# A change to a kernel

A Trainium2 kernel in raw Bass. Each change is traced through the code before it is run; then its result is given, and at the end why.

## The inputs

From the reference program:

~~~python
D_MODEL = 1024
BATCH = 1
SEQ = 512
DEPTH = 1
D_MIX = D_MODEL
GLA_WIDTH = D_MIX // 2
GLA_HEADS = 4
GLA_DK = GLA_WIDTH // 2 // GLA_HEADS
GLA_DV = GLA_WIDTH // GLA_HEADS
GLA_RANK = 16
GLA_TAU = 16.0
GLA_CHUNK = 64
DSA_WIDTH = D_MIX - GLA_WIDTH
DSA_HEADS = 8
DSA_DH = DSA_WIDTH // DSA_HEADS
DSA_PATTERN = ((128, 1), (512, 4), (2048, 16))
DSA_BLOCK = 128
REL_BUCKETS = 32
REL_MAX_DIST = 2048
D_FF = 4 * D_MODEL
EPS = 1e-6
NEG = -1e30
IN_SPLITS = (
    GLA_HEADS * GLA_DK,
    GLA_HEADS * GLA_DK,
    GLA_WIDTH,
    GLA_WIDTH,
    GLA_RANK,
    DSA_WIDTH,
    DSA_WIDTH,
    DSA_WIDTH,
)
D_IN = sum(IN_SPLITS)
SB_HEADS = 8
SB_HEAD_DIM = 64
SB_WIDTH = SB_HEADS * SB_HEAD_DIM
Q_BLOCK = 128
HG_HEADS = 4
HG_KEY_DIM = 128
HG_VAL_DIM = 128
HG_KEY_WIDTH = HG_HEADS * HG_KEY_DIM
HG_WIDTH = HG_HEADS * HG_VAL_DIM
HG_CHUNK = 64
MIX_WIDTH = SB_WIDTH + HG_WIDTH
FFN_HIDDEN = -(-8 * D_MODEL // (3 * 256)) * 256
IN_WIDTH = sum(IN_SIZES)
def setup_inputs(seed=0):
    out = dict(first_inputs(seed))
    for name, value in second_inputs(seed + 1).items():
        if name != "x":
            out[name + "_2"] = value
    return out
def setup_inputs(seed=0):
    import zlib
    import numpy as np
    out = dict(_drawn_inputs(seed))
    spreads = {}
    factors = {'gla_norm_g': 5.605,
     'rel_bias': 4.231,
     'mlp_norm_g': 2.961,
     'norm1_g_2': 4.21,
     'q_norm_g_2': 28.356,
     'k_norm_g_2': 27.544,
     'lb_table_2': 3.498,
     'hg_norm_g_2': 8.0,
     'norm2_g_2': 13.297}
    for name, (base, spread) in spreads.items():
        noise = np.random.default_rng([zlib.crc32(name.encode()), seed]).standard_normal(out[name].shape)
        drawn = base * np.exp(spread * noise) if base else spread * noise
        out[name] = __import__('jax').numpy.asarray(drawn.astype(out[name].dtype))
    for name, factor in factors.items():
        out[name] = (out[name] * factor).astype(out[name].dtype)
    return out
~~~

## The kernel

This version passes the check below. Parts that the changes do not touch are left out, as marked.

~~~python
import math
from contextlib import ExitStack
import numpy as np
import concourse.bass as bass
from concourse import mybir
F32 = mybir.dt.float32
F32R = mybir.dt.float32r
U8 = mybir.dt.uint8
ALU = mybir.AluOpType
ACT = mybir.ActivationFunctionType
P = 128
S = 512
D = 1024
# ... lines 14 to 39 left out
    def sig(self, *key, by=1):
        name = NAMED.get(key[0], key[0])
        if name not in self.sems:
            self.sems[name] = [self.new(name), 0, self]
        s = self.sems[name]
        assert s[2] is self and key not in self.at, key
        s[1] += by
        self.at[key] = (s[0], s[1])
        return s[0], by
    def wait_ge(self, *keys):
        for key in keys:
            sem, value = self.at[key]
            if self.seen.get(id(sem), 0) < value:
                self.e.wait_ge(sem, value)
                self.seen[id(sem)] = value
# ... lines 55 to 66 left out
        self.g, self.u, self.c, self.i, self.st = g, u, c, i, st
# ... lines 68 to 70 left out
class Plan:
    def __init__(self):
        units = []
        def add(st, name, lo, hi, kt, cols, k0=0):
# ... lines 75 to 105 left out
        for u, (st, name, i, kt, cols, k0) in enumerate(units):
# ... lines 107 to 113 left out
        turn = []
# ... lines 115 to 117 left out
        for u, (st, name, i, kt, cols, k0) in enumerate(units):
# ... lines 119 to 146 left out
    def start(self, st):
        return self.stage[st][0].v0
# ... lines 149 to 161 left out
def build_program(nc, A, out):
    with ExitStack() as ctx:
        plan = Plan()
        at, sems = {}, {}
        def new_sem(name):
# ... lines 167 to 178 stand in the diff
            return [sb(f"{name}{i}", S) for i in range(n)]
        sm = sb("small", 184)
# ... lines 181 to 183 left out
        first_in = nc.alloc_sbuf_tensor_at("gains_hT", [P, 64 + 8 * S], F32, offset=gains_at)[:, :]
# ... lines 185 to 187 left out
        WH = [sb(f"WH{i}", PIECE, F32R) for i in range(HL)]
        WL = [sb(f"WL{i}", PIECE, F32R) for i in range(HL)]
# ... lines 190 to 197 stand in the diff
        assert mark % PAGE == 0
        top[0] = mark + 46 * PAGE
# ... lines 200 to 206 left out
        cu_f = nc.alloc_sbuf_tensor_at("cu_f", [P, 10 * P + 3 * S], F32, offset=mark + 8 * PAGE)[:, :]
# ... lines 208 to 210 left out
        RAW += [nc.alloc_sbuf_tensor_at(f"RAW{i}", [P, PIECE], F32, offset=mark + (8 + 2 * i) * PAGE)[:, :]
                for i in range(RAWS, EARLY)]
        temps = top[0]
        gx_, gb_, gt_ = two("gX", 5), two("gB", 4), two("gT")
# ... lines 215 to 226 left out
        zb, eb2, wT, hs = two("zb", 3) + sq[0:1], two("eb"), two("wT"), two("hs")
# ... lines 228 to 236 left out
        hn = sq + two("hn", 1)
# ... lines 238 to 246 left out
        assert all(x % PAGE == 0 for x in (sb_end_at, hq_at))
        top[0] = mark
# ... lines 249 to 254 stand in the diff
        stat = [sm[:, 4 * i:4 * i + 4] for i in range(32)]
        m_, ea, eb_, lb, olb = (sm[:, 128 + 4 * i:132 + 4 * i] for i in range(5))
        operands = {}
        for st in plan.stage:
# ... lines 259 to 264 left out
            elif st[0] == "f2":
                operands[st] = (AH1, AL1, ("f1", st[1]))
            elif st[0] == "dn":
                operands[st] = (AH2, AL2, ("gu", st[1]))
            elif st[0] == "f1":
                operands[st] = (NH, NL, "n_mlp")
            elif st[0] == "gu":
# ... lines 272 to 289 left out
        def high(p):
# ... lines 291 to 300 left out
        def bank_of(*key):
            return FB[fb["bank"][key]]
# ... lines 303 to 314 left out
        def head_time(c, hh, step):
            return gla_time(c, 14 + 8 * hh + step)
        def h_time(i, late=0.0):
            return T_H + 0.1 + R3 * (i + 2) + late
        def dil_done(hp):
            return T_A1 + R1 * (4 * hp + 6) + 0.9
        def mixed2_done(k):
            return max(plan.start("br0") - 6.2 + k, h_time(8 * (k - 4) + 16, 1.9) if k >= 4 else 0)
# ... lines 323 to 325 left out
            return (2.6, 4.1, 8.1, 12.1)[p - HL] if p < ADDED else plan.used[p - HL] + 0.1
        def low_time(p):
# ... lines 328 to 334 stand in the diff
            return max(t.v1, ready[operands[t.st][2]]) + more
        def calm(t, more):
            base = due(t)
            if t.st in ("hq", "hf", "hg"):
# ... lines 339 to 344 left out
        def qk_time(t, more):
            return qk_start[t.i + (4 if t.st == "kS" else 0)] + more
        def up_time(t, more):
            return max(due(t, 2.0), due(plan.stage[t.st][t.i - 1], 9.2)) + more
        def square_time(ph, k):
            st = {"mlp": "wo1", "second": ("f2", 3), "ffn": "wo2"}[ph]
            return plan.stage[st][k].v1 + 2.0
        def tensor():
# ... lines 353 to 358 left out
            def products():
                for t, k, part in plan.order():
# ... lines 361 to 382 left out
                    if part == 0:
# ... lines 384 to 387 left out
                        pe.wait_ge(high(p), hi(x, k0 + k))
# ... lines 389 to 401 left out
                    elif t.c == t.sets - 1 and (k in last_k or whole):
                        mm.then_inc(*pe.sig("product", "block", t.u, k))
# ... lines 404 to 411 stand in the diff
                bank2, free2 = take("mean", "scaled")
                pe.wait_ge(("square_sum", "second", 7), *free)
                e.matmul(bank, ones1k, acc, start=True, stop=True).then_inc(*pe.sig("mean", "second"))
                pe.wait_ge(("square_sum_2", 7), *free2)
                e.matmul(bank2, ones1k, acc2, start=True, stop=True).then_inc(*pe.sig("mean", "scaled"))
            def columns(ph, time):
                yield time
                bank, free = take("columns", ph)
                pe.wait_ge(("scale", ph), *free)
                for j in range(NT):
                    mm = e.transpose(bank[:, j:j + 1], rs[0:1, j * P:(j + 1) * P], ident[0:1, 0:1])
                mm.then_inc(*pe.sig("columns", ph))
# ... lines 424 to 429 left out
            def low_rank():
                yield plan.stage["vG"][3].v1 + 6
                bank, free = take("low_rank")
                pe.wait_ge(("const",), ("low_rank_rows", 3), *free)
# ... lines 434 to 436 left out
            def gla(c):
# ... lines 438 to 455 left out
                for hh in range(2):
                    pe.wait_ge(("gla_x", c, 64, 1), *banks[hh][1])
# ... lines 458 to 465 left out
                for hh in range(2):
# ... lines 467 to 469 left out
                    pe.wait_ge(("gla_x", c, 128, 1), *free)
# ... lines 471 to 475 left out
                    pe.wait_ge(("gla_x", c, 256, 1), *free)
# ... lines 477 to 480 left out
                for hh in range(2):
                    h = 2 * c + hh
                    yield head_time(c, hh, 0)
                    pe.wait_ge(("gla_keep", c, hh, 64), ("gla_far", c, hh), *evacuated("vG"))
# ... lines 485 to 494 stand in the diff
                       (2, 2 * P, 2 * P, P), (2, far[2][0], 3 * P, P), (3, 3 * P, 3 * P, P)]
                for n, (j, a0, t0, w) in enumerate(seq):
# ... lines 497 to 499 left out
            def attention(name, T, R, q, apart, qs, ks, vs, zbuf, wbuf, q_key, k_key, v_keys, fence):
                for s in range(NA + 3):
# ... lines 502 to 520 left out
                    if 2 <= s <= NA + 1:
                        hp, i = ORDER[s - 2]
                        for p in range(2):
# ... lines 524 to 527 left out
                            for j in range(i + 1):
                                mm = e.transpose(bank[:, j * P:(j + 1) * P], z[:, j * P:(j + 1) * P], ident)
# ... lines 530 to 539 left out
                                     ks[64 * p:64 * p + 64, hp, 0:n], start=True, stop=True).then_inc(*pe.sig(name + "_z", s, p))
            def qk_means(st):
# ... lines 542 to 549 stand in the diff
                    bank, free = take("hg_prod", i)
                    if n == 0:
# ... lines 552 to 563 left out
                    if n == 1:
                        yield h_time(i, 1.5)
# ... lines 566 to 577 left out
            def turns():
                yield T_H + 0.3
                for j in (1, 3):
                    bank, free = take("turn", j)
                    pe.wait_ge(*evacuated("vH"), *free)
                    e.matmul(bank, turn, vH[:, j, :], start=True, stop=True).then_inc(*pe.sig("turn", j))
            def hgrn_sums():
                for h in range(4):
                    yield h_time(8 * h + 9, 1.7)
# ... lines 587 to 596 stand in the diff
                attention("dil", T_A1, R1, 0.57, False, qD, kD, vD, zs, pT, lambda hp: freed(plan.stage["qD"][hp]),
                          lambda hp: freed(plan.stage["kD"][hp]), evacuated("vD"), [("gla_end",)]),
                mean("mlp", mean_time["mlp"]), mean_second(), columns("second", T_DS + 26), qk_means("qS"), qk_means("kS"),
                attention("stick", T_A2, R2, 1.68, True, qS, kS, vS, zb, wT, lambda hp: ("qk", "qS", hp),
                          lambda hp: ("qk", "kS", hp), evacuated("vS"), [("qk", "kS", 3)]),
                hgrn(), turns(), hgrn_sums(), mean("ffn", mean_time["ffn"]))
        def root_act(key, ms, y, *waits, unit=1.0):
            act.wait_ge(("eps",), *waits)
            act.e.activation(y, ms, ACT.Ln, bias=eps_col, scale=unit).then_inc(*act.sig("act_root", key))
            act.wait_ge(("act_root", key))
            act.e.activation(y, y, ACT.Exp, scale=-0.5).then_inc(*act.sig("root", key))
        def root_square(key, y, a, *waits):
            dve.wait_ge(("root", key), *waits)
            dve.e.tensor_tensor(a, y, y, ALU.mult).then_inc(*dve.sig("dve_root", key, 0))
        def root_better(key, ms, a, unit=1.0):
            dve.wait_ge(("dve_root", key, 0))
            dve.e.scalar_tensor_tensor(a, ms, EPS / unit, a, ALU.add, ALU.mult).then_inc(*dve.sig("dve_root", key, 1))
            dve.wait_ge(("dve_root", key, 1))
            dve.e.tensor_scalar(a, a, -0.5 * unit, 1.5, ALU.mult, ALU.add).then_inc(*dve.sig("dve_root", key, 2))
# ... lines 616 to 618 left out
        def sigmoid_act(key, x, e_, *waits):
            act.wait_ge(*waits)
# ... lines 621 to 625 left out
        def sigmoid_dve(key, x, e_):
            dve.wait_ge(("sigmoid_a", key, 2))
            dve.e.scalar_tensor_tensor(e_, x, 0.0, e_, ALU.min, ALU.subtract).then_inc(*dve.sig("sigmoid_v", key))
# ... lines 629 to 634 stand in the diff
            e = act.e
            def prologue():
                yield -30.0
                e.preload_act_table_set("natural_log_exp_and_others")
                e.dma_start(first_in, A["xT"][:, 0:64 + S]).then_inc(*act.sig("x0", by=16))
                for i in (1, 2, 4, 6):
                    e.dma_start(hT[:, i, :], x_src[:, i, :]).then_inc(*act.sig(f"x{i}", by=16))
                for k in range(1, 8):
                    yield -19.0 + k
                    if k == 6:
                        e.dma_start(cf, A["c_f32"]).then_inc(*act.sig("const", by=16))
                    act.wait_ge(*x_in(0), *x_in(k))
                    e.activation(NH[:, k, :], hT[:, k, :], ACT.Copy, scale=g_attn[:, k:k + 1]).then_inc(*act.sig(*hi("n_attn", k)))
                for k in range(8):
                    yield first_square(k)
                    square("attn", k, acc if k == 0 else sq[k % 2], 1.0,
                           x_in(k) + ([("square_sum", "attn", k - 2)] if k > 2 else []))
            def square(ph, k, to, scale, waits):
                act.wait_ge(*waits)
                name = "square_2" if ph == "scaled" else "square"
                e.activation(to, hT[:, k, :], ACT.Square, scale=scale).then_inc(*act.sig(name, ph, k))
            def splits():
                for p, (u, k, m) in enumerate(plan.pieces):
                    if p in loaded:
                        continue
                    yield split_time(p)
                    n = m * plan.units[u][4]
                    act.wait_ge((f"raw{raw_slot[p]}", p))
                    if p >= HL:
                        u0, k0, m0 = plan.pieces[p - HL]
                        act.wait_ge(("product", "block", u0, k0 + m0 - 1))
                    e.activation(WH[p % HL][:, 0:n], RAW[raw_slot[p]][:, 0:n], ACT.Copy).then_inc(*act.sig("high", p))
            def negated():
                for p, (u, k, m) in enumerate(plan.pieces):
                    if p >= ADDED:
                        yield split_time(p) + (8.0 if p in loaded else 1.5)
                        n = m * plan.units[u][4]
# ... lines 672 to 678 stand in the diff
                yield T_DS + 0.1
                root_act("second", bank_of("mean", "second"), acc, ("mean", "second"))
                yield T_DS + 4.0
                root_act("scaled", sq[1], rs, ("second_mean",))
            def columns(ph, time):
                yield time + 0.1
                act.wait_ge(("columns", ph))
                e.activation(rcol, bank_of("columns", ph)[:, 0:NT], ACT.Copy).then_inc(*act.sig("scale_columns", ph))
                give(("columns", ph), ("scale_columns", ph))
            def natural(st, v, ph):
                for t in plan.stage[st]:
# ... lines 690 to 694 left out
                    o = e.activation(v[:, j, c * UC:(c + 1) * UC], bank[:, 0:UC], ACT.Copy, scale=rcol[:, j:j + 1])
# ... lines 696 to 701 left out
            def sigmoid1(st, t, x, e_, *waits):
                yield calm(t, 2.0)
                sigmoid_act((st, t.i), x, e_, freed(t), *waits)
# ... lines 705 to 708 left out
            def gla(c):
                gp, ee, B64, B128 = gb_
                B256 = gp
                qd, ki, x64, x256, x128_ = gx_
                d0, d1 = gt_
# ... lines 714 to 717 left out
                e.activation(gp, bank_of("gla_gate", c), ACT.Identity, bias=gate_b[:, c:c + 1]).then_inc(*act.sig("gla_a", c, 0))
                give(("gla_gate", c), ("gla_a", c, 0))
                act.wait_ge(("gla_a", c, 0))
                e.activation(ee, gp, ACT.Abs).then_inc(*act.sig("gla_a", c, 1))
                act.wait_ge(("gla_a", c, 1))
                e.activation(ee, ee, ACT.Exp, scale=-1.0).then_inc(*act.sig("gla_a", c, 2))
                act.wait_ge(("gla_a", c, 2))
                e.activation(ee, ee, ACT.Ln, bias=1.0).then_inc(*act.sig("gla_a", c, 3))
# ... lines 726 to 736 left out
                for hh in range(2):
# ... lines 738 to 742 left out
                    b = bank_of("gla_128", c, hh)
                    e.activation(AT[hh][:, 512:640], b[:, 0:P], ACT.Copy)
                    e.activation(AT[hh][:, 1152:1280], b[:, P:2 * P], ACT.Copy).then_inc(*act.sig("gla_near", c, hh))
                    give(("gla_128", c, hh), ("gla_near", c, hh))
                    act.wait_ge(("gla_256", c, hh))
                    e.activation(AT[hh][:, 640:1152], bank_of("gla_256", c, hh), ACT.Copy).then_inc(*act.sig("gla_far", c, hh))
                    give(("gla_256", c, hh), ("gla_far", c, hh))
                for hh in range(2):
                    h = 2 * c + hh
                    yield head_time(c, hh, 1)
                    act.wait_ge(("gla_sum", h))
# ... lines 754 to 761 stand in the diff
                e.activation(NH[:, k, :], (mixed if st == "mixed" else mixed2)[:, k, :], ACT.Copy).then_inc(*act.sig(*hi(st, k)))
            def dilated():
                for s in range(NA + 3):
                    if 2 <= s <= NA + 1:
# ... lines 766 to 768 left out
                        for p in range(2):
# ... lines 770 to 772 left out
                            e.activation(pT[p][:, 0:n], FB[2 + p][:, 0:n], ACT.Copy).then_inc(*act.sig("dil_w", s - 2, p))
# ... lines 774 to 781 left out
            def stick():
                q = 1.68
                for s in range(NA + 3):
                    if 1 <= s <= NA + 1:
                        yield T_A2 + R2 * s + q + 0.05
                    if 2 <= s <= NA + 1:
                        hp, i = ORDER[s - 2]
                        n = (i + 1) * P
                        for p in range(2):
# ... lines 791 to 793 left out
                            e.activation(wT[p][:, 0:n], FB[2 + p][:, 0:n], ACT.Copy).then_inc(*act.sig("stick_w", s - 2, p))
# ... lines 795 to 802 left out
                    if s < NA:
# ... lines 804 to 806 left out
                        for p in range(2):
                            ee = eb2[p][:, 0:n]
                            act.wait_ge(("stick_abs", s, p))
                            e.activation(ee, ee, ACT.Exp).then_inc(*act.sig("stick_e", s, p))
                        for p in range(2):
                            ee = eb2[p][:, 0:n]
                            act.wait_ge(("stick_e", s, p))
                            e.activation(ee, ee, ACT.Ln, bias=1.0).then_inc(*act.sig("stick_l", s, p))
            def operand_row(ph, name, k, time, gain, waits):
                yield time
                act.wait_ge(*waits)
                e.activation(NH[:, k, :], hT[:, k, :], ACT.Copy, scale=gain[:, k:k + 1]).then_inc(*act.sig(*hi(name, k)))
            def squares(ph):
                for k in range(8):
# ... lines 821 to 824 left out
                    if ph == "second":
                        yield square_time(ph, k) + 0.5
                        back = [("acc2_free",)] if k == 0 else [("square_sum", ph, k)] if k == 1 else [("square_sum_2", k - 2)]
                        if k >= 1:
                            act.wait_ge(("square_sum", ph, k))
                        square("scaled", k, acc2 if k == 0 else sq[k % 2], g_fin[:, k:k + 1], [("h", ph, k), *back])
            def relu2(g):
                def one_(t):
# ... lines 833 to 837 left out
                    e.activation(AH1[:, t.i, :], f, ACT.Copy).then_inc(*act.sig(*hi(("f1", g), t.i)))
                return [one_(t) for t in plan.stage["f1", g]]
# ... lines 840 to 845 left out
            def qk_norm(st):
                def one_(t):
                    u, o = t.i % 2, (qS if st == "qS" else kS)[:, t.i, :]
                    back = [("qk", st, t.i - 2)] if t.i >= 2 else [("qk", "qS", t.i + 2)] if st == "kS" else second_end
# ... lines 850 to 855 stand in the diff
            def hg_f():
                def one_(t):
# ... lines 858 to 865 left out
            def hgrn():
                def local(key, m, B, d, waits):
                    act.wait_ge(*waits)
# ... lines 869 to 888 left out
                def copies():
                    for h in range(4):
# ... lines 891 to 899 left out
                        e.activation(a[:, 1152:1280], b[:, P:2 * P], ACT.Copy).then_inc(*act.sig("hg_near", h))
                        give(("hg_128", h), ("hg_near", h))
                        act.wait_ge(("hg_256", h))
                        e.activation(a[:, 640:1152], bank_of("hg_256", h), ACT.Copy).then_inc(*act.sig("hg_far", h))
                        give(("hg_256", h), ("hg_far", h))
                def keys():
                    for h in range(4):
                        yield T_H + 0.6 if h == 0 else h_time(8 * h - 3, 1.2)
                        act.wait_ge(("hk", h), *(stick_end if h == 0 else [("hg_prod", 8 * h - 8)]))
                        odd = hk[:, h, :].rearrange("p (c w t) -> p c w t", c=2, w=2)[:, :, 1, ::-1]
                        e.activation(hkr.rearrange("p (c t) -> p c t", c=2), odd, ACT.Copy).then_inc(*act.sig("keys_turned", h))
                def turns():
                    yield T_H + 1.5
                    for j in (1, 3):
                        act.wait_ge(("turn", j))
                        e.activation(vH[:, j, :], bank_of("turn", j), ACT.Copy).then_inc(*act.sig("values_turned", j))
                        give(("turn", j), ("values_turned", j))
                def norms():
                    for h in range(4):
                        yield h_time(8 * h + 10, 1.7)
                        act.wait_ge(("hg_sum", h))
# ... lines 921 to 926 stand in the diff
            def gate_sigmoids():
                def one_(t):
                    u, h = t.i % 2, (t.i - 6) // 3
                    yield due(t, 2.0)
                    back = stick_end if t.i < 4 else [("gate", "hg", 3)] if t.i < 6 else [("hg_x", 8 * h + 7, 1), ("hg_prod", 8 * h)]
# ... lines 932 to 935 left out
            def gated():
                for t in plan.stage["br1"]:
                    yield t.v1 + 1.3
                    act.wait_ge(("mixed_gl", t.i), ("hg_out", 3))
                    e.activation(mh[:, t.i, :], gate[t.i], ACT.Copy).then_inc(*act.sig(*hi("gated", t.i)))
            def swiglu(g):
                def gate(t):
                    u = 2 * ((t.i // 2) % 3)
                    yield due(t, 2.0)
                    sigmoid_act((("gu", g), t.i), ft2[u], ft2[u + 1], freed(t))
                    yield due(t, 7.0)
                    sigmoid_exp((("gu", g), t.i), ft2[u + 1])
                def up(t):
                    k = (t.i // 2) % 8
                    yield up_time(t, 1.0)
# ... lines 951 to 957 stand in the diff
            streams += [mixed_split("mixed", k, T_A1 - 2.0 + 0.2 * k, [("gla_out", k), ("product", "block", plan.last_unit("vD"), k)])
                        for k in range(4)]
            streams += [dilated()]
            streams += [mixed_split("mixed", k, dil_done(k - 4), [("dil_out", k - 4)]) for k in range(4, 8)]
            streams += [squares("mlp")]
            streams += [operand_row("mlp", "n_mlp", k, square_time("mlp", k), g_mlp, [("h", "mlp", k), part_end("wo0")])
                        for k in range(4)]
            streams += [operand_row("mlp", "n_mlp", k, plan.start(("f1", 0)) + 1.0 + 0.1 * k, g_mlp,
                                    [("h", "mlp", k), ("product", "block", plan.last_unit("wo1"), k - 4)]) for k in range(4, 8)]
            streams += [root("mlp", mean_time["mlp"])]
            for g in range(4):
                streams += relu2(g)
            streams += [operand_row("second", "n_second", k, square_time("second", k), g_fn,
                                    [("h", "second", k), ("gain_product",), part_end(("f1", 3))]) for k in range(8)]
            streams += [squares("second"), root_second(), columns("second", T_DS + 26), lower_bound()]
# ... lines 973 to 997 left out
        def vector():
            e = dve.e
            def prologue():
                yield -29.0
                e.memset(eps_col, EPS).then_inc(*dve.sig("eps"))
                yield -20.5
                dve.wait_ge(*x_in(0))
                e.tensor_scalar(NH[:, 0, :], hT[:, 0, :], g_attn[:, 0:1], None, ALU.mult).then_inc(*dve.sig("first_row"))
                at[hi("n_attn", 0)] = at["first_row",]
                for k in range(8):
                    yield -18.9 + k if k else -20.4
                    row("attn", "n_attn", k, g_attn, x_in(k))
            def early_low():
                for p in range(ADDED):
# ... lines 1012 to 1014 left out
                    dve.wait_ge(("high", p), (f"raw{raw_slot[p]}", p))
                    e.tensor_tensor(WL[p % HL][:, 0:n], RAW[raw_slot[p]][:, 0:n], WH[p % HL][:, 0:n].bitcast(F32),
                                    ALU.subtract).then_inc(*dve.sig("low_first", p))
            def row(ph, name, k, gain, waits):
                dve.wait_ge(hi(name, k), *waits)
                e.scalar_tensor_tensor(NL[:, k, :], hT[:, k, :], gain[:, k:k + 1], NH[:, k, :].bitcast(F32), ALU.mult,
                                       ALU.subtract).then_inc(*dve.sig(*lo(name, k)))
            def operand_row(ph, name, k, time, gain, waits):
                yield time + 0.1
                row(ph, name, k, gain, waits)
            def sums(ph):
                for k in range(8):
                    yield first_square(k) + 0.05 if ph == "attn" else square_time(ph, k) + 0.35
                    if k:
                        dve.wait_ge(("square", ph, k), ("square", ph, 0) if k == 1 else ("square_sum", ph, k - 1))
                        e.tensor_tensor(acc, acc, sq[k % 2], ALU.add).then_inc(*dve.sig("square_sum", ph, k))
                    else:
                        at["square_sum", ph, 0] = at["square", ph, 0]
                    if ph == "second":
                        yield square_time(ph, k) + 0.55
                        if k:
                            dve.wait_ge(("square_2", "scaled", k), ("square_2", "scaled", 0) if k == 1 else ("square_sum_2", k - 1))
                            e.tensor_tensor(acc2, acc2, sq[k % 2], ALU.add).then_inc(*dve.sig("square_sum_2", k))
                        else:
# ... lines 1039 to 1044 stand in the diff
                root_better(key, bank_of(*bank), sq[0])
                give(bank, ("dve_root", key, 1))
                yield time + 3
                root_last(key, rs, sq[0])
                at["scale", ph] = at["dve_root", key, 3]
            def root_second():
                yield T_DS + 1
                root_square("second", acc, sq[0])
                yield T_DS + 2
                root_better("second", bank_of("mean", "second"), sq[0])
                give(("mean", "second"), ("dve_root", "second", 1))
                yield T_DS + 3
                root_last("second", acc, sq[0])
                dve.wait_ge(("dve_root", "second", 3))
                e.tensor_tensor(sq[1], acc, acc, ALU.mult).then_inc(*dve.sig("second_square"))
                dve.wait_ge(("second_square",), ("mean", "scaled"))
                e.tensor_tensor(sq[1], bank_of("mean", "scaled"), sq[1], ALU.mult).then_inc(*dve.sig("second_mean"))
                give(("mean", "scaled"), ("second_mean",))
# ... lines 1063 to 1069 left out
                e.tensor_tensor(rs, rs, acc, ALU.mult).then_inc(*dve.sig("scale", "second"))
# ... lines 1071 to 1075 left out
            def bands():
                for half, n in enumerate(BAND):
                    yield 24.7 + half
                    dve.wait_ge(("band", half))
                    e.tensor_copy(rows[half][:, 0:n], bank_of("band", half)[0:8, 0:n]).then_inc(*dve.sig("band_rows", half))
                    give(("band", half), ("band_rows", half))
            def low_rank():
                yield plan.stage["vG"][3].v1 + 6.1
                dve.wait_ge(("low_rank",))
                e.tensor_copy(glT, bank_of("low_rank")[0:16, :]).then_inc(*dve.sig("low_rank_turned"))
                give(("low_rank",), ("low_rank_turned",))
            def put(st, dst, scale=1.0, waits=()):
                for t in plan.stage[st]:
                    yield due(t)
                    bank, ph = bank_for(t), scale_of[operands[t.st][2]]
                    dve.wait_ge(("product", "tile", t.g), ("scale", ph), *waits)
# ... lines 1092 to 1095 left out
            def silu_gate(st, dst, gain, tmp, waits):
                def one_(t):
                    o, x = dst(t.i), tmp[t.i % 2]
                    yield due(t)
                    dve.wait_ge(("product", "tile", t.g), ("scale", scale_of[operands[t.st][2]]), *waits)
# ... lines 1101 to 1107 left out
            def gla(c):
                gp, ee, B64, B128 = gb_
                B256 = gp
                qd, ki, x64, x256, x128_ = gx_
                d0, d1 = gt_
# ... lines 1113 to 1121 left out
                e.scalar_tensor_tensor(gp, gp, 0.0, ee, ALU.min, ALU.subtract).then_inc(*dve.sig("gla_log", c))
# ... lines 1123 to 1136 left out
                def decay(m, B, d, waits):
                    b0, b1 = halves(B, m)
                    dve.wait_ge(("gla_scan", c, m), *waits)
                    r = b0[:, :, m - 1:m].to_broadcast(list(b0.shape))
                    e.tensor_tensor(halves(d, m)[0], r, b0, ALU.subtract).then_inc(*dve.sig("gla_d", c, m))
                def values(m, d, x, waits):
                    dve.wait_ge(("gla_decay", c, m, 0), *waits)
                    e.tensor_tensor(halves(x, m)[0], halves(d, m)[0], halves(kc, m)[0], ALU.mult).then_inc(*dve.sig("gla_x", c, m, 0))
                    dve.wait_ge(("gla_decay", c, m, 1))
                    e.tensor_tensor(halves(x, m)[1], halves(d, m)[1], halves(qc, m)[1], ALU.mult).then_inc(*dve.sig("gla_x", c, m, 1))
# ... lines 1147 to 1154 left out
                dve.wait_ge(("gla_x", c, 64, 1))
                decay(256, B256, d0, [])
                yield gla_time(c, 8.5)
                for hh in range(2):
                    a = AT[hh]
                    dve.wait_ge(("gla_diag", c, hh), ("masks",), ("gla_sum", hh) if c else ("gla_zero", hh))
                    e.copy_predicated(a[:, 0:S].rearrange("p (j t) -> p j t", j=NT),
                                      gla_mask.unsqueeze(1).to_broadcast([P, NT, P]),
                                      bank_of("gla_diag", c, hh).rearrange("p (j t) -> p j t", j=NT)).then_inc(
# ... lines 1164 to 1166 left out
                values(256, d0, x256, [("gla_256", 0, 1)] if c else [])
                yield gla_time(c, 11) + 0.1
                for hh in range(2):
                    dve.wait_ge(("gla_64", c, hh), ("gla_keep", c, hh, 0))
                    keep_level(64, bank_of("gla_64", c, hh), AT[hh], lev_mask[6][:, 0:64]).then_inc(*dve.sig("gla_keep", c, hh, 64))
                    give(("gla_64", c, hh), ("gla_keep", c, hh, 64))
# ... lines 1173 to 1189 stand in the diff
                    at["gla_end",] = at["gla_out", 3]
            def keep_level(m, bank, a, mask):
# ... lines 1192 to 1195 left out
            def mixed_split(st, k, time, waits):
                yield time + 0.05
                dve.wait_ge(hi(st, k), *waits)
                e.tensor_tensor(NL[:, k, :], (mixed if st == "mixed" else mixed2)[:, k, :], NH[:, k, :].bitcast(F32),
                                ALU.subtract).then_inc(*dve.sig(*lo(st, k)))
# ... lines 1201 to 1239 left out
            def stick():
                q = 1.68
                for s in range(NA + 3):
# ... lines 1243 to 1245 left out
                    if 1 <= s <= NA:
# ... lines 1247 to 1250 left out
                        ee = [eb2[p][:, 0:n] for p in range(2)]
                        for p in range(2):
                            dve.wait_ge(("stick_l", s - 1, p))
                            e.scalar_tensor_tensor(ee[p], z[p], 0.0, ee[p], ALU.max, ALU.add).then_inc(*dve.sig("stick_sp", s - 1, p))
# ... lines 1255 to 1258 left out
                        for p in range(2):
                            dve.wait_ge(("stick_sum", s - 1, p))
                            e.tensor_tensor(z[p], z[p], ee[p], ALU.subtract).then_inc(*dve.sig("stick_log", s - 1, p))
                    if s < NA:
# ... lines 1263 to 1266 left out
                        ee = [eb2[p][:, 0:n] for p in range(2)]
                        for p in range(2):
                            dve.wait_ge(("stick_z", s, p), ("const",), ("qk", "kS", 2), ("qk", "kS", 3))
# ... lines 1270 to 1272 left out
                        for p in range(2):
# ... lines 1274 to 1276 left out
                            e.scalar_tensor_tensor(ee[p], z[p], -1.0, z[p], ALU.mult, ALU.min).then_inc(*dve.sig("stick_abs", s, p))
# ... lines 1278 to 1284 left out
            def relu2(g):
                def one_(t):
                    f = ft1[t.i % 3]
                    yield due(t)
                    dve.wait_ge(("product", "tile", t.g), ("scale", "mlp"))
                    if t.i >= 3:
                        dve.wait_ge(lo(("f1", g), t.i - 3))
                    elif g:
                        dve.wait_ge(lo(("f1", g - 1), t.i + 5 if t.i < 3 else 0))
                        dve.wait_ge(lo(("f1", g - 1), 7))
                    e.scalar_tensor_tensor(f, bank_for(t), 0.0, rs, ALU.max, ALU.mult).then_inc(*dve.sig("evac_v", t.g))
                    yield due(t, 3.0)
                    dve.wait_ge(hi(("f1", g), t.i))
                    e.tensor_tensor(AL1[:, t.i, :], f, AH1[:, t.i, :].bitcast(F32), ALU.subtract).then_inc(*dve.sig(*lo(("f1", g), t.i)))
                return [one_(t) for t in plan.stage["f1", g]]
            def gain_product():
                yield plan.start(("f2", 3))
                dve.wait_ge(*x_in(0), lo(("f1", 0), 0))
                e.tensor_tensor(g_fn, g_fin, g_n1, ALU.mult).then_inc(*dve.sig("gain_product"))
                at["acc2_free",] = at["gain_product",]
            def lower_bound():
# ... lines 1306 to 1310 left out
                e.tensor_tensor(ea, la, m_, ALU.subtract).then_inc(*dve.sig("lb", 1))
                e.tensor_tensor(eb_, lb2, m_, ALU.subtract).then_inc(*dve.sig("lb", 2))
# ... lines 1313 to 1324 left out
            def qk_norm(st, dst, gcol):
                def one_(t):
                    u, o = t.i % 2, dst[:, t.i, :]
                    y, a, key, bank = zb[u], eb2[u], ("qk", st, t.i), ("qk_mean", st, t.i)
# ... lines 1329 to 1334 stand in the diff
                    root_better(key, bank_of(*bank), a)
                    give(bank, ("dve_root", key, 1))
                    yield qk_time(t, 10.7)
# ... lines 1338 to 1355 left out
            def hgrn():
                def scan(h, c, dst, waits):
                    dve.wait_ge(("masks",), ("hf_log", h), *waits)
                    n = {64: 0, 128: 1, 256: 2}[c]
                    e.tensor_tensor_scan(dst, reset[n], hB[:, h, :], 0.0, ALU.mult, ALU.add).then_inc(*dve.sig("hg_scan", h, c))
                def far_decay(h, m, B):
# ... lines 1362 to 1364 left out
                    e.tensor_tensor(b0, r, b0, ALU.subtract).then_inc(*dve.sig("hg_d", (h, m), 0))
# ... lines 1366 to 1405 left out
                def decays():
                    for i, (h, n) in enumerate(TASKS):
# ... lines 1408 to 1412 left out
                        d0, d1 = halves(dd[x], m)
# ... lines 1414 to 1420 left out
                        e.tensor_tensor(d0, r, b0, ALU.subtract).then_inc(*dve.sig("hg_d", i, 0))
                        if m < 64:
                            e.tensor_tensor(d1, b1, r, ALU.subtract).then_inc(*dve.sig("hg_d", i, 1))
# ... lines 1424 to 1436 left out
                def stores():
# ... lines 1438 to 1441 left out
                    for i, (h, n) in enumerate(TASKS):
                        yield h_time(i + 1, 1.5)
                        a, bank = ATh[h % 2], bank_of("hg_prod", i)
# ... lines 1445 to 1452 left out
                                              bank.rearrange("p (c t) -> p c t", c=2)).then_inc(*dve.sig("hg_keep", i))
                        give(("hg_prod", i), ("hg_keep", i))
# ... lines 1455 to 1460 stand in the diff
                        root_better(key, bank_of(*bank), hn[2], unit=8.0)
                        give(bank, ("dve_root", key, 1))
                        yield h_time(8 * h + 15, 1.7)
                        root_last(key, hn[1], hn[2])
                        dve.wait_ge(("dve_root", key, 3))
                        e.tensor_tensor(hn[1], OB, hn[1], ALU.mult).then_inc(*dve.sig("hg_normed", h))
                        ob["free"] = ("hg_normed", h)
                        yield h_time(8 * h + 16, 1.6)
                        dve.wait_ge(("hg_normed", h), ("gate", "hg", h))
                        e.tensor_tensor(mixed2[:, 4 + h, :], mixed2[:, 4 + h, :], hn[1], ALU.mult).then_inc(*dve.sig("hg_out", h))
# ... lines 1471 to 1484 left out
            def branches():
# ... lines 1486 to 1489 left out
                for t in plan.stage["br1"]:
# ... lines 1491 to 1498 left out
                    e.tensor_tensor(ml[:, t.i, :], gate[t.i], mh[:, t.i, :].bitcast(F32),
                                    ALU.subtract).then_inc(*dve.sig(*lo("gated", t.i)))
            def swiglu(g):
                def gate(t):
# ... lines 1503 to 1505 left out
                    dve.wait_ge(("product", "tile", t.g), ("scale", "ffn"))
                    if t.i >= 6:
                        dve.wait_ge(lo(("gu", g), (t.i // 2) - 3))
                    elif g:
                        dve.wait_ge(lo(("gu", g - 1), 7))
# ... lines 1511 to 1514 left out
                    dve.wait_ge(("sigmoid", (("gu", g), t.i)))
# ... lines 1516 to 1518 left out
                def up(t):
# ... lines 1520 to 1525 left out
                    dve.wait_ge(hi(("gu", g), k), ("evac_v", t.g))
                    e.tensor_tensor(AL2[:, k, :], x, AH2[:, k, :].bitcast(F32), ALU.subtract).then_inc(*dve.sig(*lo(("gu", g), k)))
# ... lines 1528 to 1594 left out
        def sync():
            e = sp.e
            def weights():
                last = {}
                for p, (u, k, m) in enumerate(plan.pieces):
# ... lines 1600 to 1607 left out
                    if q is not None:
                        sp.wait_ge(low(q) if q < ADDED else ("high", q))
# ... lines 1610 to 1679 left out
def lay_out(x):
# ... lines 1681 to 1700 left out
    gu = np.stack([gt.reshape(D, FF2 // P, P), up.reshape(D, FF2 // P, P)], 2).reshape(D, 2 * FF2)
# ... lines 1702 to 1724 left out
~~~

## The check

Each version is built for the chip and then run in the instruction-level simulator with its race detector on. The run must end, and the outputs must be finite and agree with the reference within bounds. A version can fail by a data race, a semaphore race, a deadlock, NaN or inf, wrong values, a read of memory that it has not written, or a refusal by the build. The simulator fills memory that was never written with NaN and refuses most reads of bytes that still belong to an earlier tile. The race detector takes semaphore waits and drains, with what follows from them, as order. Queue order serves between TensorE's matmuls and transposes, except in the row-tile case below; on another engine it does not order a compute instruction's write after an earlier compute instruction's read, whatever the distance. It also counts as data races, when nothing orders them, two engines on one PSUM bank and 32-partition quadrant, reads included; two matmuls from different row tiles of one tiling mode into one bank and quadrant; and two Pool instructions in which different Q7 cores both read or both write the same 16 partitions, the cores being counted from each operand's start partition. A wait on an engine's compute instruction covers its earlier compute instructions. Most reads of SBUF or PSUM bytes last written under another tensor's name are refused, padding included.

## Change 1, to the kernel above

~~~diff
--- before.py
+++ after.py
@@ -167,12 +167,16 @@
             return ctx.enter_context(nc.semaphore(str(name)))
         pe, dve, act, pool, sp = (Lane(e, at, sems, new_sem) for e in (nc.tensor, nc.vector, nc.scalar, nc.gpsimd, nc.sync))
         top = [(nc.sbuf_base + 63) // 64 * 64]
+        places = {}
         def sb(name, cols, dt=F32, parts=P):
             size = cols * (1 if dt == U8 else 4)
             place = top[0]
             top[0] = place + (size + 63) // 64 * 64
+            places[name] = place
             assert top[0] <= nc.sbuf_usable_end, (name, top[0], nc.sbuf_usable_end)
             return nc.alloc_sbuf_tensor_at(name, [parts, cols], dt, offset=place)[:, :]
+        def rounded(name, n):
+            return [nc.alloc_sbuf_tensor_at(f"{name}{i}_r", [P, S], F32R, offset=places[f"{name}{i}"])[:, :] for i in range(n)]
         def rows_of(name, k, dt=F32):
             return sb(name, k * S, dt).rearrange("p (k s) -> p k s", k=k)
         def two(name, n=2):
@@ -190,8 +194,11 @@
         RAW = [sb(f"RAW{i}", PIECE) for i in range(RAWS)]
         NH, NL = rows_of("NH", 8, F32R), rows_of("NL", 8, F32R)
         cf = sb("cf", 4 * P + S)
-        ident, ones1k, turn, ones64 = (cf[:, i * P:(i + 1) * P] for i in range(4))
+        ident = cf[:, 0:P]
         gmask = cf[:, 4 * P:4 * P + S]
+        ones_all = nc.alloc_sbuf_tensor_at("ones_r", [P, 3 * P], F32R, offset=places["cf"] + 4 * P)[:, :]
+        ones_r = [ones_all[:, i * P:(i + 1) * P] for i in range(3)]
+        ones1k, turn = (a.bitcast(F32) for a in ones_r[0:2])
         rs, acc = sb("rs", S), sb("acc", S)
         sq = two("sq")
         mark = top[0]
@@ -249,6 +256,7 @@
         ml = rows_of("ml", 8, F32R)
         top[0] = mark
         AH2, AL2, ft2 = rows_of("AH2", 8, F32R), rows_of("AL2", 8, F32R), two("ft2", 6)
+        sq_r, gt_r, zb_r, eb_r, hn_r = rounded("sq", 2), rounded("gT", 2), rounded("zb", 2), rounded("eb", 2), rounded("hn", 1)
         ps = [ctx.enter_context(nc.psum_tensor(f"bank{i}", [P, S], F32))[:, :] for i in range(8)]
         GB, FB, OB = ps[0:3], ps[3:7], ps[7]
         eps_col, rcol, g_fn, gqk2, one = sm[:, 159:160], sm[:, 160:164], sm[:, 164:172], sm[:, 172:174], sm[:, 174:175]
@@ -328,7 +336,7 @@
             return split_time(p) + (9.5 if p in loaded else 3.0 if p >= ADDED else 0.05)
         def first_square(k):
             return -10.0 + k if k < 4 else 4.2 + 0.1 * k
-        mean_time = {"attn": 24.0, "mlp": plan.start(("f1", 0)) + 7.3, "ffn": plan.start(("gu", 0)) + 6}
+        mean_time = {"attn": 24.0, "mlp": plan.start(("f1", 0)) + 9, "ffn": plan.start(("gu", 0)) + 8}
         T_DS = plan.start("qS") + 8
         ready = {"n_attn": 28.0, "n_mlp": mean_time["mlp"] + 3.3, "n_ffn": mean_time["ffn"] + 3.3, "n_second": T_DS + 15.0}
         def due(t, more=1.0):
@@ -404,8 +412,15 @@
             def mean(ph, time):
                 yield time
                 bank, free = take("mean", ph)
-                pe.wait_ge(("const",), ("square_sum", ph, 7), *free)
-                e.matmul(bank, ones1k, acc, start=True, stop=True).then_inc(*pe.sig("mean", ph))
+                if ph == "attn":
+                    pe.wait_ge(("ones_rounded",), ("square_sum", ph, 7), *free)
+                    e.matmul(bank, ones1k, acc, start=True, stop=True).then_inc(*pe.sig("mean", ph))
+                else:
+                    pe.wait_ge(("mean_low", ph), *free)
+                    mean_of(bank, ones_r[0], *sq_r).then_inc(*pe.sig("mean", ph))
+            def mean_of(bank, ones, high, rest):
+                e.matmul(bank, ones, high, start=True, stop=False)
+                return e.matmul(bank, ones, rest, start=False, stop=True)
             def mean_second():
                 yield T_DS
                 bank, free = take("mean", "second")
@@ -485,10 +500,10 @@
                     if ob["free"]:
                         pe.wait_ge(ob["free"])
                     sum_values("gla_sum", vG, h, AT[hh])
-                    yield head_time(c, hh, 2)
+                    yield head_time(c, hh, 3.6)
                     bank, free = take("gla_mean", h)
-                    pe.wait_ge(("gla_square", h), *free)
-                    e.matmul(bank, ones1k, gb_[1], start=True, stop=True).then_inc(*pe.sig("gla_mean", h))
+                    pe.wait_ge(("mean_low", ("gla", h)), *free)
+                    mean_of(bank, ones_r[0], *gt_r).then_inc(*pe.sig("gla_mean", h))
             def sum_values(name, vs, h, a):
                 far = {0: (512, 3), 1: (896, 2), 2: (1152, 1)}
                 seq = [(0, far[0][0], P, 3 * P), (0, 0, 0, P), (1, P, P, P), (1, far[1][0], 2 * P, 2 * P),
@@ -542,8 +557,8 @@
                 for t in plan.stage[st]:
                     yield qk_time(t, 7.5)
                     bank, free = take("qk_mean", st, t.i)
-                    pe.wait_ge(("qk_square", st, t.i), *free)
-                    e.matmul(bank, ones64, wT[t.i % 2], start=True, stop=True).then_inc(*pe.sig("qk_mean", st, t.i))
+                    pe.wait_ge(("mean_low", (st, t.i)), *free)
+                    mean_of(bank, ones_r[2], zb_r[t.i % 2], eb_r[t.i % 2]).then_inc(*pe.sig("qk_mean", st, t.i))
             def hgrn():
                 for i, (h, n) in enumerate(TASKS):
                     yield h_time(i)
@@ -587,10 +602,10 @@
                     pe.wait_ge(("hg_keep", 8 * h + 7), ("hg_far", h), ("values_turned", 1), ("values_turned", 3), *evacuated("vH"))
                     pe.wait_ge(ob["free"])
                     sum_values("hg_sum", vH, h, ATh[h % 2])
-                    yield h_time(8 * h + 11, 1.7)
+                    yield h_time(8 * h + 11, 3.0)
                     bank, free = take("hg_mean", h)
-                    pe.wait_ge(("hg_square", h), *free)
-                    e.matmul(bank, ones1k, hn[0], start=True, stop=True).then_inc(*pe.sig("hg_mean", h))
+                    pe.wait_ge(("mean_low", ("hg", h)), *free)
+                    mean_of(bank, ones_r[0], sq_r[1], hn_r[0]).then_inc(*pe.sig("hg_mean", h))
             every_block = {plan.last_unit(st) for st in ("vD", "wo0", "wo1", "gs")}
             yield from merge(
                 early(), products(), mean("attn", mean_time["attn"]), columns("attn", 30.0), bands(), low_rank(), gla(0), gla(1),
@@ -629,6 +644,12 @@
         def sigmoid_exp(key, e_):
             act.wait_ge(("sigmoid_v", key))
             act.e.activation(e_, e_, ACT.Exp).then_inc(*act.sig("sigmoid", key))
+        def mean_high(key, x, to, *waits):
+            act.wait_ge(*waits)
+            act.e.activation(to, x, ACT.Copy).then_inc(*act.sig("mean_high", key))
+        def mean_low(key, x, high, to):
+            dve.wait_ge(("mean_high", key))
+            dve.e.tensor_tensor(to, x, high.bitcast(F32), ALU.subtract).then_inc(*dve.sig("mean_low", key))
         def part_end(st):
             return ("product", "tile", plan.stage[st][-1].g)
         def scalar():
@@ -672,7 +693,14 @@
                         act.wait_ge(high(p))
                         e.activation(WL[p % HL][:, 0:n], WH[p % HL][:, 0:n].bitcast(F32), ACT.Copy,
                                      scale=-1.0).then_inc(*act.sig("high_negated", p))
+            def ones():
+                yield 16.0
+                act.wait_ge(("const",))
+                e.activation(ones_all, cf[:, P:4 * P], ACT.Copy).then_inc(*act.sig("ones_rounded"))
             def root(ph, time):
+                if ph != "attn":
+                    yield time - 1.8
+                    mean_high(ph, acc, sq_r[0], ("square_sum", ph, 7))
                 yield time + 0.1
                 root_act(("norm", ph), bank_of("mean", ph), rs, ("mean", ph))
             def root_second():
@@ -754,8 +782,9 @@
                     if hh:
                         act.wait_ge(("gla_out", h - 1))
                     e.activation(ee, OB, ACT.Square).then_inc(*act.sig("gla_square", h))
-                    yield head_time(c, hh, 2) + 0.2
-                    root_act(("gla", h), bank_of("gla_mean", h), d0, ("gla_mean", h), ("gla_x", c, 256, 1), unit=8.0)
+                    mean_high(("gla", h), ee, gt_r[0], ("gla_square", h), ("gla_x", c, 256, 1))
+                    yield head_time(c, hh, 3.6) + 0.2
+                    root_act(("gla", h), bank_of("gla_mean", h), d0, ("gla_mean", h), unit=8.0)
             def mixed_split(st, k, time, waits):
                 yield time
                 act.wait_ge(*waits)
@@ -850,6 +879,8 @@
                     yield qk_time(t, 0.2)
                     act.wait_ge(freed(t), *back)
                     e.activation(wT[u], o, ACT.Square).then_inc(*act.sig("qk_square", st, t.i))
+                    yield qk_time(t, 1.5)
+                    mean_high((st, t.i), wT[u], zb_r[u], ("qk_square", st, t.i))
                     yield qk_time(t, 7.7)
                     root_act(("qk", st, t.i), bank_of("qk_mean", st, t.i), zb[u], ("qk_mean", st, t.i))
                 return [one_(t) for t in plan.stage[st]]
@@ -921,6 +952,7 @@
                         if h:
                             act.wait_ge(("hg_out", h - 1))
                         e.activation(hn[0], OB, ACT.Square).then_inc(*act.sig("hg_square", h))
+                        mean_high(("hg", h), hn[0], sq_r[1], ("hg_square", h))
                         yield h_time(8 * h + 12, 1.7)
                         root_act(("hg", h), bank_of("hg_mean", h), hn[1], ("hg_mean", h), unit=8.0)
                 return [decays(), fars(), copies(), keys(), turns(), norms()]
@@ -951,7 +983,7 @@
                     act.wait_ge(freed(t))
                     e.activation(AH2[:, k, :], ft2[2 * ((t.i // 2) % 3)], ACT.Copy).then_inc(*act.sig(*hi(("gu", g), k)))
                 return [up(t) if t.i % 2 else gate(t) for t in plan.stage["gu", g]]
-            streams = [prologue(), splits(), negated(), root("attn", mean_time["attn"]), columns("attn", 30.0)]
+            streams = [prologue(), ones(), splits(), negated(), root("attn", mean_time["attn"]), columns("attn", 30.0)]
             streams += [natural("vG", vG, "attn"), natural("vD", vD, "attn")]
             streams += silu_gates("gG", lambda i: mixed[:, i, :], gt_, lambda i: [("gate", "gG", i - 2)] if i >= 2 else [])
             streams += [gla(0), gla(1)]
@@ -1039,6 +1071,9 @@
                             at["square_sum_2", 0] = at["square_2", "scaled", 0]
             def root(ph, time):
                 key, bank = ("norm", ph), ("mean", ph)
+                if ph != "attn":
+                    yield time - 0.9
+                    mean_low(ph, acc, *sq_r)
                 yield time + 1
                 root_square(key, rs, sq[0], ("mean", ph))
                 yield time + 2
@@ -1173,17 +1208,19 @@
                 for hh in range(2):
                     h = 2 * c + hh
                     bank = ("gla_mean", h)
-                    yield head_time(c, hh, 3)
-                    root_square(("gla", h), d0, d1, ("gla_x", c, 128, 1))
-                    yield head_time(c, hh, 4)
+                    yield head_time(c, hh, 2.2)
+                    mean_low(("gla", h), gb_[1], *gt_r)
+                    yield head_time(c, hh, 4.4)
+                    root_square(("gla", h), d0, d1)
+                    yield head_time(c, hh, 5.1)
                     root_better(("gla", h), bank_of(*bank), d1, unit=8.0)
                     give(bank, ("dve_root", ("gla", h), 1))
-                    yield head_time(c, hh, 5)
+                    yield head_time(c, hh, 5.8)
                     root_last(("gla", h), d0, d1)
                     dve.wait_ge(("dve_root", ("gla", h), 3))
                     e.tensor_tensor(d0, OB, d0, ALU.mult).then_inc(*dve.sig("gla_normed", h))
                     ob["free"] = ("gla_normed", h)
-                    yield head_time(c, hh, 6)
+                    yield head_time(c, hh, 6.5)
                     dve.wait_ge(("gla_normed", h), ("gate", "gG", h))
                     e.tensor_tensor(mixed[:, h, :], mixed[:, h, :], d0, ALU.mult).then_inc(*dve.sig("gla_out", h))
                 if c:
@@ -1329,6 +1366,8 @@
                     yield due(t)
                     dve.wait_ge(("product", "tile", t.g), ("scale", "second"))
                     e.tensor_tensor(o, bank_for(t), rs, ALU.mult).then_inc(*dve.sig("evac_v", t.g))
+                    yield qk_time(t, 3.5)
+                    mean_low((st, t.i), wT[u], zb_r[u], eb_r[u])
                     yield qk_time(t, 8.7)
                     root_square(key, y, a)
                     yield qk_time(t, 9.7)
@@ -1455,6 +1494,8 @@
                 def norms():
                     for h in range(4):
                         key, bank = ("hg", h), ("hg_mean", h)
+                        yield h_time(8 * h + 11, 1.6)
+                        mean_low(key, hn[0], sq_r[1], hn_r[0])
                         yield h_time(8 * h + 13, 1.7)
                         root_square(key, hn[1], hn[2])
                         yield h_time(8 * h + 14, 1.7)
~~~

### Trace

1. Hunks in order.
- `places` and `rounded`: F32R tensors `{name}{i}_r` laid over existing F32 buffers.
- `ones_all` ("ones_r", F32R, 3·P columns) at `places["cf"] + 4 * P` bytes; `ones1k` and `turn` become F32 bitcasts of it; `ones64` becomes `ones_r[2]`.
- Aliases `sq_r`, `gt_r`, `zb_r`, `eb_r`, `hn_r`.
- `mean_time` for mlp and ffn moves later.
- PE `mean` (for mlp and ffn), gla, `qk_means`, `hgrn_sums`: a single matmul becomes `mean_of`, two F32R matmuls into one bank, waiting on `mean_low`.
- New `mean_high` (ACT) and `mean_low` (DVE), each with a new semaphore.
- ACT `ones()` at 16.0, and `mean_high` in root, gla, qk_norm, norms. The wait `("gla_x", c, 256, 1)` moves to `mean_high`.
- DVE `mean_low` in the same four places. gla `root_square` loses `("gla_x", c, 128, 1)`. Times shift.

2. Does `ones_all` cover the right bytes? The offset is 4·128 = 512 bytes, which is column 128 of `cf`. The length is 384 columns, so it ends at column 512, where `gmask` starts. `ones()` copies `cf[:, P:4*P]` onto exactly the same bytes, after `("const",)`. The order ones1k, turn, ones64 is kept as indices 0, 1, 2. Constants such as 1/1024, 1/64, 0 and 1 have one mantissa bit and survive rounding. The lines that lay out `c_f32` are left out.

3. Who reads "ones_r" first? The attn mean at 24.0 waits `("ones_rounded",)`, recorded at 16.0. Every later use (`mean_second`, `turns`, `mean_of`) is a later PE instruction behind that wait. Before the change this same mean waited `("const",)`; that order still follows through ACT's wait. No `cf` slice over columns 128 to 511 is still named. `ident` and `gmask` bytes keep the name "cf". The bodies of `early()` and `bands()` are left out.

4. Alias addresses. `two` calls `sb(f"{name}{i}", S)`, so `places` holds sq0, sq1, gT0, gT1, zb0, zb1, eb0, eb1 and hn0, all allocated before the `rounded` line. `hn = sq + two("hn", 1)` gives hn[0] = sq0, hn[1] = sq1 and hn[2] = "hn0". So `hn_r[0]` overlays hn[2], and `sq_r[1]` overlays hn[1]. Aliases take no new space.

5. Operand legality. Both `mean_of` operands are F32R, written by ACT Copy and DVE subtract with a `.bitcast(F32)` input, and the output is a [128, 512] fp32 bank. The Trainium skill's page "PSUM — Partial Sum Buffer" allows 512 fp32 columns per matmul, and says a matmul without the first flag adds where the first one set the bits. `start=True` then `start=False` on the same columns therefore sums high and low.

6. mlp and ffn, with time = T. ACT at T−1.8 writes sq0_r from `acc` after `("square_sum", ph, 7)`. DVE at T−0.9 writes sq1_r after `mean_high`. PE reads both at T.
- Earlier readers of sq0 and sq1 are the DVE sums k = 6 and 7, covered by that wait.
- `root_square(key, rs, sq[0], ("mean", ph))` overwrites sq0 only after the matmuls finish, and it rewrites it under "sq0" before `root_better` reads it.
- For mlp, the next write of sq1 under its own name is a later ACT square. ACT has by then waited `("mean", ph)` in `root_act`.
- `acc` is read by `mean_high` and `mean_low`, both upstream of `("mean", ph)`, so its later overwrite is covered the same way.

7. Is `("square_sum", ph, 7)` recorded by T−1.8? Sums are emitted at `v1 + 2.35` of wo1 or wo2 tile 7. For mlp, T−1.8 = start + 7.2, against the passing PE wait at start + 7.3. For ffn it is start + 6.2, against start + 6. For mlp the first use is 0.1 earlier than before; whether the key is recorded by then depends on the plan's times, which are left out.

8. gla, h = 0..3. ACT writes gT0_r (d0's bytes) after `gla_square` and `("gla_x", c, 256, 1)`. Could d0 still be read? `values(256, d0, ...)` is the last DVE reader and it raises that key. The PE products read x, not d. For h = 1 and 3, ACT has waited `("gla_out", h - 1)`, which covers the DVE reads of d0 and d1 for the previous head.

9. `mean_low` writes gT1_r (d1's bytes), and the `("gla_x", c, 128, 1)` wait is gone. Is the DVE read of d1 ordered before this DVE write? The chain is `mean_low` → `mean_high` → `gla_x 256,1`, which covers earlier DVE instructions. The call `values(128, ...)` falls in left-out lines. PE waits on it before the 256 wait, and its products feed `gla_near` and `gla_sum`. If it is emitted in lines 1147 to 1154, it precedes `values(256, ...)` and is covered. No printed DVE line after the 256 call reads d1.

10. gla continued. `root_act` writes d0 after `("gla_mean", h)`, which is attached to the second matmul; matmuls complete in program order. `root_square` writes d1 after `root`. Both are full [128, 512] rewrites under the old names. Step order is ACT 1, DVE 2.2, PE 3.6, ACT 3.8, DVE 4.4 to 6.5, all below the head spacing of 8. The square of the next head overwrites `ee` after `gla_out`, which follows `mean_low`'s read of `gb_[1]`.

11. qk_norm, u = i % 2. ACT at +1.5 writes zb_r[u]. DVE at +3.5 writes eb_r[u]. PE runs at +7.5, `root_act` at +7.7.
- `back` waits `("qk", st, i−2)`, or `("qk", "qS", i+2)` for kS 0 and 1. That key closes the DVE use of zb[u] and eb2[u] from the previous trip.
- The same key covers `mean_low`'s earlier read of `wT[u]`.
- On qS 0 and 1 the writes to zb and eb move earlier, but they stay behind `second_end` and `freed(t)`, which guard the `wT` write beside them.
- The stick attention reads zb and eb2 only after rewriting them behind `("qk", "kS", 2), ("qk", "kS", 3)`.

12. hg norms. The ACT square at about 8h+10 writes sq0, then `mean_high` writes sq1_r. For h ≥ 1 `("hg_out", h - 1)` covers the DVE reads of hn[1] and hn[2]. For h = 0 the earlier readers of sq1 are in `root_second`, far upstream of `("hg_sum", 0)`.
- Times: DVE at (8h+11, 1.6), PE at (8h+11, 3.0), `root_act` at (8h+12, late 1.7).
- The PE key must exist first, so R3 + 1.7 > 3.0 is needed, that is R3 > 1.3. R3 is left out.
- `root_act` and `root_square` overwrite the aliases only after `hg_mean`.

13. Banks. `take` for gla_mean and hg_mean moves later. The bank rotation code is left out. No cycle appears in the printed waits, since each chain runs ACT → DVE → PE → ACT in emission order.

14. Values. High plus low reproduces the squares to the precision of the rounded remainder, so each mean stays close to the fp32 mean.

15. Weighing. No printed line shows an unordered access or a read under a stale name. The riskiest new access is `mean_low` writing gT1_r after the 128-level wait was dropped. It should be closed by `("gla_x", c, 256, 1)` in `mean_high`. The remaining risks are the emission margins in steps 7 and 12, which would show as a build refusal, and an unseen user of the aliased bytes. A pass is the likeliest result.

Verdict before the run: it passes the check (chance of passing: 66 in 100).

### Result

The version passed the check. It also gave the right result on a Trainium2 chip.

## Why change 1 passed

A near version read memory that it had not written, or went out of bounds:

~~~text
RuntimeError: Attempt to read data for sbuf tensor cf_67 (id: 24) accessed memory that's potentially conflicting with
  - ones_r_68 (line 199, 
~~~

From that version to this one:

~~~diff
--- before.py
+++ after.py
@@ -195,8 +195,9 @@
         NH, NL = rows_of("NH", 8, F32R), rows_of("NL", 8, F32R)
         cf = sb("cf", 4 * P + S)
-        ident, ones1k, turn, ones64 = (cf[:, i * P:(i + 1) * P] for i in range(4))
+        ident = cf[:, 0:P]
         gmask = cf[:, 4 * P:4 * P + S]
         ones_all = nc.alloc_sbuf_tensor_at("ones_r", [P, 3 * P], F32R, offset=places["cf"] + 4 * P)[:, :]
         ones_r = [ones_all[:, i * P:(i + 1) * P] for i in range(3)]
+        ones1k, turn = (a.bitcast(F32) for a in ones_r[0:2])
         rs, acc = sb("rs", S), sb("acc", S)
         sq = two("sq")
~~~

The weak place is the overlay of "ones_r" on `cf`. `ones_all` starts at `places["cf"] + 4 * P`, 512 bytes in, which is column 128. It spans 3·128 columns, up to column 512, where `gmask` begins. Once `ones()` runs `e.activation(ones_all, cf[:, P:4 * P], ACT.Copy)`, those bytes belong to "ones_r".

The rule comes from the check as stated and from the message. Most reads of SBUF or PSUM bytes last written under another tensor's name are refused.

The passing version keeps to it with `ident = cf[:, 0:P]` and `ones1k, turn = (a.bitcast(F32) for a in ones_r[0:2])`. Every printed reader of those columns after the copy uses the new name, behind `("ones_rounded",)`; the copy itself still reads `cf[:, P:4 * P]`, before the bytes change name.

The near version kept `ones1k` and `turn` as slices of `cf`. Its message reports a read of `cf_67` conflicting with `ones_r_68`. The reading instruction is not named. It is likely `e.matmul(bank, ones1k, acc, start=True, stop=True)` in the attn mean at 24.0, after the copy at 16.0. That matmul also stands in the passing kernel, where `ones1k` carries the new name; before the change no second name covered those bytes.

A read ordered behind the copy would likely find usable constants on a chip (not run).

The trace in hindsight. The forecast was right. Steps 2 and 3 decided it: the overlay covers columns 128 to 511, and "No `cf` slice over columns 128 to 511 is still named" is the point the near version missed. Two sentences are false as worded, without harm to the forecast. In step 3, one `cf` slice over those columns is still named: `ones()` reads `cf[:, P:4 * P]`, at a time when the bytes still belong to "cf". In step 9, printed DVE lines after the 256 call do read d1: `root_better(...)` and `root_last(...)` of each head, but those of the first head of a pair are covered by the `("gla_out", h - 1)` wait of step 8.

Step 15 ranked the gT1_r write as riskiest and did not single out the renaming.

Several steps rested on left-out lines: 2 (the contents of `c_f32`, guessed), 3 (`early()`, `bands()`), 7 (plan times), 9 (place of `values(128, ...)`), 11 (`second_end`), 12 (R3) and 13 (`take`). The build and the clean simulator run settle these doubts for the checker, including the margins of steps 7 and 12. The separate chip run gave the right result.

To carry over. When a change lays a new tensor name over part of an existing buffer and writes through it, list every slice of the old name that falls in those bytes, and check that each later read is taken from the new name or follows a rewrite under the old one.
